# A change to a kernel

A Trainium2 kernel in raw Bass. Each change is traced through the code before it is run; then its result is given, and at the end why.

## The inputs

From the reference program:

~~~python
D_MODEL = 1024
BATCH = 1
SEQ = 256
DEPTH = 4
N_MIXERS = 3
N_LAYERS_A = (DEPTH + 2) // 3
N_LAYERS_B = (DEPTH + 1) // 3
N_LAYERS_C = DEPTH // 3
A_HEADS = 8
A_DK = 128
A_DV = 128
A_QK_W = A_HEADS * A_DK
A_V_W = A_HEADS * A_DV
A_CONV = 4
A_CHUNK = 64
A_IN_W = 2 * A_QK_W + 2 * A_V_W + 2 * A_HEADS
B_DH = 64
B_HEADS = D_MODEL // (2 * B_DH)
B_BLOCK = 128
REL_BUCKETS = 32
REL_MAX_DIST = 128
C_CHUNK = 128
C_HALF = 2 * D_MODEL
C_GROUPS = 8
C_GW = C_HALF // C_GROUPS
N_EXPERTS = 16
N_GROUPS = 4
EXPERTS_PER_GROUP = N_EXPERTS // N_GROUPS
TOP_K = 2
D_EXPERT = 512
DN_ALPHA = (2 * DEPTH) ** 0.25
DN_BETA = (8 * DEPTH) ** -0.25
EPS = 1e-5
kernel_name = "hybrid_deltanet_diffattn_gmlp_groupmoe"
_drawn_inputs = setup_inputs
def setup_inputs(seed: int = 0) -> dict:
    key = jax.random.key(seed)
    ks = iter(jax.random.split(key, 40))
    f32 = jnp.float32
    def nrm(shape, scale):
        return jax.random.normal(next(ks), shape, f32) * scale
    def gain(shape):
        return 1.0 + nrm(shape, 0.02)
    nA, nB, nC = N_LAYERS_A, N_LAYERS_B, N_LAYERS_C
    a_decay = jax.random.uniform(next(ks), (nA, A_HEADS), f32, 1.0, 16.0)
    dt = jnp.exp(jax.random.uniform(next(ks), (nA, A_HEADS), f32, math.log(1e-3), math.log(1e-1)))
    return {
        "x": nrm((BATCH, SEQ, D_MODEL), 1.0),
        "ln_mix_g": gain((DEPTH, D_MODEL)),
        "ln_mix_b": nrm((DEPTH, D_MODEL), 0.02),
        "ln_ffn_g": gain((DEPTH, D_MODEL)),
        "ln_ffn_b": nrm((DEPTH, D_MODEL), 0.02),
        "a_w_in": nrm((nA, D_MODEL, A_IN_W), D_MODEL ** -0.5),
        "a_conv": nrm((nA, A_CONV, 2 * A_QK_W + A_V_W), A_CONV ** -0.5),
        "a_a_log": jnp.log(a_decay),
        "a_dt_bias": dt + jnp.log(-jnp.expm1(-dt)),
        "a_norm_g": gain((nA, A_DV)),
        "a_w_out": nrm((nA, A_V_W, D_MODEL), A_V_W ** -0.5 * DN_BETA),
        "b_w_in": nrm((nB, D_MODEL, 3 * D_MODEL), D_MODEL ** -0.5),
        "b_lambda": nrm((nB, 4, B_DH), 0.1),
        "b_norm_g": gain((nB, 2 * B_DH)),
        "b_w_out": nrm((nB, D_MODEL, D_MODEL), D_MODEL ** -0.5 * DN_BETA),
        "rel_bias": nrm((REL_BUCKETS, B_HEADS), 0.2),
        "c_w_in": nrm((nC, D_MODEL, 2 * C_HALF), D_MODEL ** -0.5),
        "c_ln_g": gain((nC, C_HALF)),
        "c_ln_b": nrm((nC, C_HALF), 0.02),
        "c_w_s": nrm((nC, C_GROUPS, C_CHUNK, C_CHUNK), C_CHUNK ** -0.5),
        "c_b_s": gain((nC, C_GROUPS, C_CHUNK)),
        "c_w_out": nrm((nC, C_HALF, D_MODEL), C_HALF ** -0.5 * DN_BETA),
        "w_router": nrm((D_MODEL, N_EXPERTS), D_MODEL ** -0.5),
        "router_bias": nrm((N_EXPERTS,), 0.01),
        "e_w1": nrm((DEPTH, N_EXPERTS, D_MODEL, D_EXPERT), D_MODEL ** -0.5),
        "e_w3": nrm((DEPTH, N_EXPERTS, D_MODEL, D_EXPERT), D_MODEL ** -0.5),
        "e_w2": nrm((DEPTH, N_EXPERTS, D_EXPERT, D_MODEL), D_EXPERT ** -0.5 * DN_BETA),
    }
def setup_inputs(seed=0):
    import zlib
    import numpy as np
    out = dict(_drawn_inputs(seed))
    spreads = {}
    factors = {'a_norm_g': 2.977, 'b_norm_g': 3.091, 'c_ln_g': 21.365, 'c_ln_b': 46.419, 'c_b_s': 14.085}
    for name, (base, spread) in spreads.items():
        noise = np.random.default_rng([zlib.crc32(name.encode()), seed]).standard_normal(out[name].shape)
        drawn = base * np.exp(spread * noise) if base else spread * noise
        out[name] = __import__('jax').numpy.asarray(drawn.astype(out[name].dtype))
    for name, factor in factors.items():
        out[name] = (out[name] * factor).astype(out[name].dtype)
    return out
~~~

## The kernel

This version passes the check below. Parts that the changes do not touch are left out, as marked.

~~~python
import math
from contextlib import ExitStack
import concourse.bass as bass
from concourse import mybir
F32 = mybir.dt.float32
ACT = mybir.ActivationFunctionType
ALU = mybir.AluOpType
AX = mybir.AxisListType.X
P = 128
D = 1024
SEQ = 256
TT = SEQ // P
KC = D // P
# ... lines 14 to 16 left out
E = 16
# ... lines 18 to 24 left out
BIG = 1e30
LEVELS = 6
CAP = 64
PASS_STEPS = 10
GATHER_STEPS = 3
# ... lines 30 to 35 stand in the diff
C_ID, C_NEG, C_LV, C_IDC, C_CUM, C_BLK, C_TRI, C_CD = 0, 128, 192, 576, 640, 768, 896, 1024
C_IOTA = C_CD + 2 * E
C_FOLD = C_IOTA + 2 * CAP
C_SLOT = C_FOLD + E
Q = 32
# ... lines 41 to 47 left out
class Turns:
    def __init__(self):
        self.count = [0] * 8
        self.at = {}
    def take(self, bank, *key):
        self.at[key] = (bank, self.count[bank])
        self.count[bank] += 1
    def loop(self, key, per_pass, passes):
        self.at[key] = list(self.count)
        self.count = [c + n * passes for c, n in zip(self.count, per_pass)]
def plan(kinds, with_moe, w):
    turns, units = Turns(), []
# ... lines 60 to 62 left out
        for tt in range(TT):
            for g in range(2):
                turns.take(2 + g, "oT", i, tt, g)
        for nh in range(2):
# ... lines 67 to 69 left out
    for k in range(KC):
        turns.take(k, "ht", 0, k)
    turns.take(0, "cols")
    turns.take(1, "relrow")
    for i, kind in enumerate(kinds):
# ... lines 75 to 137 left out
        else:
# ... lines 139 to 150 left out
                turns.take(g % 4, "uT", i, g)
            for nh in range(2):
                for tt in range(TT):
                    turns.take(4 + 2 * tt + nh, "y", i, tt, nh)
# ... lines 155 to 165 stand in the diff
            for k in range(KC):
                turns.take(CG_BANKS[k], "cg", i, k)
            turns.loop(("moe", i), PAIR_TURNS, E // 2)
            units.append(("moe", i))
        if i < len(kinds) - 1:
            for k in range(KC):
                turns.take(k, "ht", 2 * i + 2, k)
    return turns.at, units
# ... lines 174 to 176 left out
def place_units(units):
# ... lines 178 to 180 left out
    def put(key, src, slot, after):
        times[slot] += 2 if src is None and (key[2] < 4 or slot == HALVES) else 1
# ... lines 183 to 185 left out
    for src, last in units:
# ... lines 187 to 197 left out
        for slot, after in soon:
            put((i,) + waiting.pop(0), None, slot, after)
        put((i,) + second, None, COMPACT, ends[ALL_KINDS[i]])
        for slot, after in free[len(soon):] + [(LATE, None)]:
            put((i,) + waiting.pop(0), None, slot, after)
        free = []
        for p in range(E // 2):
            for step, part in enumerate(((0, 1), (2, 3), None, (4,), (5,))):
                if part is None:
# ... lines 207 to 217 left out
def trunk(nc, w, out, kinds=ALL_KINDS, with_moe=True):
    at, units = plan(kinds, with_moe, w)
    loads, where = place_units(units)
    n_layers = len(kinds)
    with ExitStack() as ctx:
        def sb(name, shape):
            return ctx.enter_context(nc.sbuf_tensor(name, shape, F32))
        def sem(name):
            return ctx.enter_context(nc.semaphore(name))
# ... lines 227 to 229 left out
        HT = sb("HT", [P, KC, SEQ])
        gB = sb("gB", [P, D])
        bB = sb("bB", [P, D])
        K_ = sb("consts_sb", [P, C_SB])
        ident = K_[:, C_ID:C_ID + P]
# ... lines 235 to 240 left out
        fold = K_[:, C_FOLD:C_FOLD + E]
# ... lines 242 to 251 left out
        lncols = sb("lncols", [P, P])
# ... lines 253 to 265 left out
        wr = sb("wr", [P, KC, 2 * E])
# ... lines 267 to 278 left out
        before = sb("before", [P, 2, 8 + E])
# ... lines 280 to 292 left out
        EGB, S = view(15360, HEADS, P), view(16384, HEADS, P)
# ... lines 294 to 330 left out
        logitT = work[:, 6144:6144 + SEQ]
# ... lines 332 to 334 left out
        XH = view(0, TT, D)
        rt = view(8192, 8, TT * E)
# ... lines 337 to 351 left out
        bank = [ctx.enter_context(nc.psum_tensor(f"bank{b}", [P, 512], F32)) for b in range(8)]
# ... lines 353 to 364 left out
        toep_in = sem("toep_in")
        cpar_in = sem("cpar_in")
        consts_set = sem("consts_set")
        var_ready = sem("var_ready")
# ... lines 369 to 374 stand in the diff
        spots_ready = sem("spots_ready")
        rows_out = sem("rows_out")
        rows_back = sem("rows_back")
        selb_step = sem("selb_step")
# ... lines 379 to 432 left out
        def wait_data(eng, *key):
            b, n = at[key]
            eng.wait_ge(filled[b], n + 1)
            return bank[b]
        def wait_copy(eng, *key):
            b, n = at[key]
            eng.wait_ge(drained[b], n + 1)
        def reads(j, tt, c, hg):
# ... lines 441 to 446 stand in the diff
        block = ctx.enter_context(nc.Block())
        @block.sync
        def _(sp):
            def load(s, src):
                sp.dma_start(ring[s][:, :, :], src).then_inc(slot_in[s], 16)
            def load_expert(s, i, p, q, skip=()):
                if q < 4:
                    e, m = p * 2 + q // 2, 4 * (q % 2)
                    flat_slot = [x[:, c * 2048:(c + 1) * 2048] for x in pieces[s] for c in range(2 // len(pieces[s]))]
                    parts = [(flat_slot[n], w[name][i, e].rearrange("(p m) n -> p m n", p=P)[:, m:m + 4, :]) for n, name in enumerate(("e_w1", "e_w3"))]
                else:
                    src = w["e_w2"][i, p * 2 + q % 2].rearrange("(p m) n -> p m n", p=P)
                    share = 4 // len(pieces[s])
                    parts = [(piece, src[:, c * share:(c + 1) * share, :]) for c, piece in enumerate(pieces[s])]
                for c, (piece, src) in enumerate(parts):
# ... lines 462 to 465 left out
            def release(last):
                if last[0] == "moe":
                    _, i, p, step = last
                    if p and step == 1:
                        sp.wait_ge(filled[4], at[("moe", i)][4] + p)
                    elif (p, step) == (E // 2 - 1, STEPS):
                        sp.wait_ge(filled[4], at[("moe", i)][4] + E // 2)
                    else:
                        sp.wait_ge(weights_read, p * STEPS + ((STEPS * (E // 2) - 1) * i + step))
                elif last[0] == "gathered":
                    b, n = at[("cg", last[1], KC - 1)]
                    sp.wait_ge(filled[b], n + 1)
                    sp.wait_ge(h_ready, 4 * last[1] + 4)
                else:
                    b, n = at[last]
# ... lines 481 to 485 left out
            for key, src, slot, after in loads:
                if key == 1:
                    sp.wait_ge(rows_for_cols, N_ROWS)
                if after is not None:
                    release(after)
                if after is not None and after[0] == "moe" and after[1] == brought:
# ... lines 492 to 495 left out
                if after is None and slot == LATE:
                    b, n = at["y", key[0], TT - 1, 1]
# ... lines 498 to 521 left out
        last_phase = phases[-1][0]
# ... lines 523 to 525 left out
        def _(pool):
# ... lines 527 to 529 left out
            pool.memset(wr[:, :, E:], 0.0).then_inc(consts_set, 1)
            pool.memset(epsc[:, 0:1], EPS).then_inc(consts_set, 1)
            pool.memset(epsc[:, 1:2], L2EPS).then_inc(consts_set, 1)
            for k in range(KC):
                wait_data(pool, "ht", 0, k)
# ... lines 535 to 537 left out
            def residual(phase, which, i):
# ... lines 539 to 545 left out
                if which and with_moe:
                    pool.wait_ge(spots_ready, i + 1)
                    for n in range(2):
                        for tt in range(TT):
                            pool.indirect_dma_start(choice_rows, bass.IndirectOffsetOnAxis(ap=spots[:, n * TT + tt:n * TT + tt + 1], axis=0),
                                                    XH[:, tt, :], None).then_inc(rows_out, 16)
# ... lines 552 to 554 left out
                if not which:
                    for k in range(KC):
                        wait_data(pool, "ht", phase, k)
                else:
                    pool.wait_ge(xhat_ready, 6 * i + 4)
# ... lines 560 to 618 left out
            for i, kind in enumerate(kinds):
# ... lines 620 to 626 left out
        def _(act):
            own = Chain(act, a_chain)
            a = nc.scalar.activation
            act.dma_start(ident, w["consts"][:, C_ID:C_ID + P]).then_inc(ident_in, 16)
            rows = [(convrows[:, j, :], w["a_conv"][j].rearrange("t (c p) -> (t c) p", p=P)) for j in range(2)]
            for n, name in enumerate(("ln_mix_g", "ln_mix_b")):
                rows.append((mixrows[DEPTH * n:DEPTH * n + DEPTH, :], w[name]))
            for n, name in enumerate(("ln_ffn_g", "ln_ffn_b")):
# ... lines 635 to 648 left out
            small.append((wr[:, :, 0:E], w["w_router"].rearrange("(p k) n -> p k n", p=P)))
# ... lines 650 to 655 left out
            def ht_chunks(phase):
                for k in range(0, KC, 2):
                    ps = wait_data(act, "ht", phase, k)
                    c = (0 if phase % 2 else 2) * 32 + (phase - 1) // 2 * 8 + k
                    emptied(a(HT[:, k, :], ps[:, 0:SEQ], ACT.Identity, scale=lncols[:, c:c + 1],
                              bias=lncols[:, c + 32:c + 33]), "ht", phase, k)
            ln_count = 0
# ... lines 663 to 672 stand in the diff
                    a(rs[:, 0, ts], mv[:, ts, 1], ACT.Sqrt, bias=epsc[:, 0:1]).then_inc(rstd_ready, 1)
            def heads_root(nn, tt):
                ahead(ACT.Sqrt)
                act.wait_ge(ss_ready, 2 * nn + tt + 1)
                a(ssq[:, 2, tt, :], ssq[:, 0, tt, :], ACT.Sqrt, bias=epsc[:, 0:1], scale=1.0 / P).then_inc(rms_ready, 1)
            def heads_out_T(i, tt, dst):
                ps = wait_data(act, "oT", i, tt, 0)
                emptied(a(dst(tt)[:, 0:4, :], wide(ps[:, :]), ACT.Copy), "oT", i, tt, 0)
            def delta(i, j, nn):
                def rates():
                    emptied(a(abr[:, 0:2, :, :].rearrange("p k t h -> p t k h"),
                              wait_data(act, "ab", i)[:, 0:32].rearrange("p (t k h) -> p t k h", t=TT, k=2), ACT.Copy), "ab", i)
                    act.wait_ge(ab_mid, 2 * j + 1)
                    own.link(a(abr[:, 4, :, :], abr[:, 3, :, :], ACT.Exp, scale=-1.0))
                    own.then(a(abr[:, 5, :, :], abr[:, 1, :, :], ACT.Exp, scale=-1.0))
                    own.then(a(abr[:, 4, :, :], abr[:, 4, :, :], ACT.Ln, bias=1.0))
                    a(gsc[:, 7, 0, :], alog[:, j, :], ACT.Exp).then_inc(ab_exp, 1)
                def rel_rows():
                    emptied(a(relrow[:, :], wait_data(act, "relrow")[0:HEADS, 0:TOEP], ACT.Copy), "relrow")
# ... lines 692 to 697 left out
                def tap(c):
# ... lines 699 to 705 left out
                    a(dst, ps[:, 0:SEQ], ACT.Copy, scale=convcols[:, j, 72 + c:73 + c]).then_inc(tap_ready, 1)
                for c in range(17):
# ... lines 708 to 712 left out
                    if c == 9:
                        emptied(a(rateT, wait_data(act, "abq", i)[:, 0:SEQ], ACT.Copy), "abq", i)
                    if c == 13:
                        rates()
                for c in range(16, 24):
# ... lines 718 to 722 left out
                    emptied(a(lnr[n % 2], ps[:, :], ACT.Ln, bias=epsc[:, 1:2]), "ss", i, n)
                    wait_copy(act, "ss", i, n)
                    a(lnr[n % 2], lnr[n % 2], ACT.Exp, scale=-0.5).then_inc(rnorm, 1)
# ... lines 726 to 734 left out
                a(gsc[:, 5, :, :], gsc[:, 3, :, :], ACT.Exp).then_inc(gexp, 1)
                for tt in range(TT):
                    for hg in range(2):
# ... lines 738 to 740 left out
                        a(half(EGB, hg), wide(ps[:, :]), ACT.Exp).then_inc(egb_ready, 1)
# ... lines 742 to 804 left out
            def attention(i, j):
                if j == 0:
                    act.wait_ge(lam_dot, 1)
                    a(lm[:, 2:4], lm[:, 0:2], ACT.Exp).then_inc(lam_exp, 1)
                for c in range(16):
                    ps = wait_data(act, "qkT", i, c)
                    emptied(a((bq, bk)[c // 8][:, c % 8, :], ps[:, 0:SEQ], ACT.Copy, scale=0.125 if c < 8 else 1.0), "qkT", i, c)
                def v_in(tt, nh):
                    emptied(a(Vb[:, tt, nh * 512:(nh + 1) * 512], wait_data(act, "v", i, tt, nh)[:, :], ACT.Copy), "v", i, tt, nh)
                for h in range(HEADS + 2):
                    if h < HEADS:
                        act.wait_ge(nmax, HEADS * j + h + 1)
                        for m in range(2):
                            a(L[h % 2][:, m, 0:P], L[h % 2][:, m, 0:P], ACT.Exp, bias=sm[:, h, m:m + 1], accum_out=sm[:, h, 4 + m:5 + m])
                            ins = a(L[h % 2][:, m, P:TOEP], L[h % 2][:, m, P:TOEP], ACT.Exp, bias=sm[:, h, 2 + m:3 + m], accum_out=sm[:, h, 6 + m:7 + m])
# ... lines 820 to 822 left out
                    if 1 <= h <= HEADS:
# ... lines 824 to 826 left out
                        emptied(a(PT[(h - 1) % 2], ps[:, 0:TOEP], ACT.Copy), "pT", i, h - 1)
                    if h >= 2:
                        g = h - 2
                        emptied(a(bO[:, g, :], wait_data(act, "ob", i, g)[:, 0:SEQ], ACT.Copy), "ob", i, g)
            def gmlp(i, j):
                for k in range(KC):
                    wait_data(act, "ht", 2 * i, k)
# ... lines 834 to 836 left out
                for u in (4, 5, 6, 7, 0, 1, 2, 3):
# ... lines 838 to 841 left out
                    if u == 7:
                        ln_rstd()
                for g in range(0, 8, 2):
                    ps = wait_data(act, "uT", i, g)
                    emptied(a(uT[:, 2 * g:2 * g + 2, :], ps[:, :].rearrange("p (a b) -> p a b", a=2), ACT.Copy), "uT", i, g)
# ... lines 847 to 856 left out
                act.dma_start(bB[:, :], bcast(w[b][i], D)).then_inc(rows_in, 16)
            def toeplitz():
                act.wait_ge(rel_out, 16)
                act.dma_start(flip, w["consts"][:, C_FLIP:C_ALL]).then_inc(toep_in, 16)
                for lo, n, off in ((0, P, P), (P, SEQ, 0)):
# ... lines 862 to 869 stand in the diff
                def pair(it, lead):
                    more = GATHER_STEPS if lead else 0
                    counted = [act.value_load(counts[0:1, bass.ds(it * 2 + j, 1)], min_val=0, max_val=SEQ) for j in range(2)]
                    def turned(j):
                        b = 2 + j
                        act.wait_ge(filled[b], it * 3 + (first[b] + 2))
                        a(hT[j], bank[b][:, SEQ:].rearrange("p (m c) -> p m c", m=4), ACT.Copy).then_inc(drained[b], 1)
                    for j in range(2):
# ... lines 878 to 881 left out
                        a(sil[j][CAP:, :], bank[b][0:CAP, :], ACT.Silu).then_inc(silu_h, 1)
                        with act.If(counted[j] > CAP):
                            with act.Fori(1, PASSES) as n:
                                with act.If(counted[j] > n * Q + Q):
                                    b0 = act.snap(steps_done)
                                    act.wait_ge(baton, b0 + (more + 2))
                                    a(m_sil[CAP:, 0:SEQ], bank[5][0:CAP, 0:SEQ], ACT.Silu).then_inc(baton, 1)
                                    act.wait_ge(baton, b0 + (more + 5))
                                    a(m_turned[:, 0:SEQ + P], bank[6][:, 0:SEQ + P], ACT.Copy).then_inc(baton, 1)
                                    act.wait_ge(baton, b0 + (more + 7))
                                    a(m_y, bank[7][:, :], ACT.Copy).then_inc(baton, 1)
                                    act.reg_add(steps_done, steps_done, PASS_STEPS + more)
                    for j in range(2):
                        if lead or j:
                            turned(j)
                        if lead and j:
                            for k in range(1, KC, 2):
# ... lines 899 to 902 left out
                                emptied(a(xc[:, k, 0:2 * SEQ], ps[:, :], ACT.Identity, scale=lncols[:, c:c + 1], bias=lncols[:, c + 32:c + 33]), "cg", i, k)
                    for j in range(2):
                        b = 2 + j
                        act.wait_ge(filled[b], it * 3 + (first[b] + 3))
                        for nh in range(2):
                            ins = a(y_[CAP * j:CAP * (j + 1), nh * 512:(nh + 1) * 512], bank[b][nh * CAP:(nh + 1) * CAP, :], ACT.Copy)
# ... lines 909 to 916 left out
            for i, kind in enumerate(kinds):
# ... lines 918 to 922 left out
                    attention(i, j)
                    for tt in range(TT):
                        heads_root(nn, tt)
                        heads_out_T(i, tt, lambda n: bOT[:, :, n * P:(n + 1) * P])
                    nn += 1
# ... lines 928 to 936 stand in the diff
                    ln_rstd(TT)
                if 1 in kinds[i + 1:i + 2]:
                    toeplitz()
                if i < n_layers - 1:
                    ht_chunks(2 * i + 2)
        @block.vector
        def _(dve):
            v = nc.vector
            own = Chain(dve, v_chain)
            def ht_chunks(phase):
                for k in range(0 if phase == 0 else 1, KC, 1 if phase == 0 else 2):
                    ps = wait_data(dve, "ht", phase, k)
                    if phase == 0:
                        emptied(v.tensor_copy(HT[:, k, :], ps[:, 0:SEQ]), "ht", phase, k)
                    else:
                        c = (0 if phase % 2 else 2) * 32 + (phase - 1) // 2 * 8 + k
                        emptied(v.tensor_scalar(HT[:, k, :], ps[:, 0:SEQ], lncols[:, c:c + 1], lncols[:, c + 32:c + 33],
                                                ALU.mult, ALU.add), "ht", phase, k)
# ... lines 955 to 966 left out
            def root(ts):
                dve.wait_ge(rstd_ready, rsq)
                c = slice(ts[0], ts[-1] + 1)
# ... lines 970 to 976 left out
            def normalise(phase, tt):
                for kh in range(2):
                    dst = src = H[:, tt, kh * 512:(kh + 1) * 512]
                    ready = xhat_ready
                    if phase % 2:
                        dst = XH[:, tt, kh * 512:(kh + 1) * 512].rearrange("t (k p) -> t k p", p=P)
                        src = H[:, tt, :].rearrange("t (p k) -> t k p", k=KC)[:, 4 * kh:4 * kh + 4, :]
                    elif tt:
                        src, ready = bank[6 + kh][:, :], drained[6 + kh]
                    v.tensor_scalar(dst, src, mv[:, tt, 0:1], rs[:, 3, tt:tt + 1], ALU.subtract, ALU.mult).then_inc(ready, 1)
            def layer_norm(phase):
                i = phase // 2 - 1
                first = at[("moe", i)]
                def bank_stats(tt, nh):
                    b = 4 + 2 * tt + nh
                    dve.wait_ge(filled[b], first[b] + E // 2)
                    if tt == 0:
                        dve.wait_ge(drained[b], first[b] + E // 2 - 1)
                        sl = H[:, 0, nh * 512:(nh + 1) * 512]
                        v.tensor_tensor(sl, bank[b][:, :], sl, ALU.add).then_inc(drained[b], 1)
                        dve.wait_ge(drained[b], first[b] + E // 2)
                        block_stats(H, 0, nh)
                    else:
                        own.then(v.bn_stats(stats[:, tt, 6 * nh:6 * nh + 6], bank[b][:, :]))
# ... lines 1001 to 1007 left out
                if phase == last_phase:
                    dve.wait_ge(rows_in, 32 * len(phases))
                    for tt in range(TT):
                        if tt:
                            root((tt,))
                        for nh in range(2):
                            c = slice(nh * 512, (nh + 1) * 512)
                            src = bank[6 + nh][:, :] if tt else H[:, tt, c]
# ... lines 1016 to 1022 left out
            def add_mixed(i, out_T):
                for tt in range(TT):
                    for nh in range(2):
# ... lines 1026 to 1028 left out
                        wait_copy(dve, "y", i, tt, nh)
                        block_stats(H, tt, nh)
                        if out_T is not None and (tt, nh) == (0, 0):
                            heads_out_T(i, 1, out_T)
                        if nh:
# ... lines 1034 to 1039 stand in the diff
            def heads_sums(X2, tt):
                own.wait()
                v.tensor_reduce(ssq[:, 0, tt, :], X2, AX, ALU.add).then_inc(ss_ready, 1)
            def heads_gain(O_, gain, tt):
                own.then(v.tensor_tensor(O_(tt), O_(tt), gain(tt), ALU.mult))
            def heads_scale(nn, O_, scale, tt):
                dve.wait_ge(rms_ready, 2 * nn + tt + 1)
                own.link(v.reciprocal(ssq[:, 1, tt, :], ssq[:, 2, tt, :]))
                own.link(v.tensor_scalar(ssq[:, 3, tt, :], ssq[:, 1, tt, :], scale, None, ALU.mult))
# ... lines 1049 to 1052 left out
            def delta(i, j, nn):
# ... lines 1054 to 1125 left out
                def inverse(tt):
# ... lines 1127 to 1147 left out
                    for hg in range(2):
                        wait_copy(dve, "R", i, tt, LEVELS - 1, hg)
                        v.tensor_tensor(half(X, hg), half(X, hg), beta(6, tt, slice(4 * hg, 4 * hg + 4)), ALU.mult).then_inc(scaled_rows, 1)
                    for hg in range(2):
                        ps = wait_data(dve, "XF", i, tt, hg)
                        v.tensor_tensor(half(Tig, hg), chunked(ps[:, 0:256]), beta(4, tt, slice(4 * hg, 4 * hg + 4)), ALU.mult).then_inc(tig_ready, 1)
# ... lines 1154 to 1248 left out
            def route(i):
                wait_copy(dve, "rt", i)
# ... lines 1251 to 1284 left out
            def experts(i, nres):
# ... lines 1286 to 1297 left out
                def pair_x(g):
                    sl = x_[:, 4 * g:4 * g + 4, :]
                    v.tensor_tensor(sl, bank[g][:, :].rearrange("p (k c) -> p k c", k=4),
                                    lncols[:, g_col + 4 * g:g_col + 4 * g + 4].unsqueeze(2).to_broadcast([P, 4, 2 * CAP]), ALU.mult).then_inc(x_scaled, 1)
# ... lines 1302 to 1347 left out
                def scattered(s):
                    for b in range(4, 8):
                        dve.wait_ge(drained[b], s + first[b])
                        dve.wait_ge(filled[b], s + (first[b] + 1))
                        v.tensor_tensor(part(b), bank[b][:, :], part(b), ALU.add).then_inc(drained[b], 1)
                def pair(it, lead):
# ... lines 1354 to 1383 left out
                    for j in range(2):
# ... lines 1385 to 1391 left out
                        v.tensor_tensor(by_m(h_[j]), bank[b][CAP:, :], sil[j][CAP:, :], ALU.mult).then_inc(drained[b], 1)
# ... lines 1393 to 1398 left out
                        with dve.If(counted[j] > CAP):
                            with dve.Fori(1, PASSES) as n:
                                with dve.If(counted[j] > n * Q + Q):
# ... lines 1402 to 1404 left out
                                    if lead:
                                        dve.wait_ge(baton, b0 + 2)
                                        v.tensor_tensor(m_x, bank[4][:, 0:SEQ].rearrange("p (k c) -> p k c", k=KC), columns(g_col, Q), ALU.mult).then_inc(baton, 1)
# ... lines 1408 to 1410 left out
                                    v.tensor_tensor(by_m(m_h[:, 0:SEQ]), bank[5][CAP:, 0:SEQ], m_sil[CAP:, 0:SEQ], ALU.mult).then_inc(baton, 1)
# ... lines 1412 to 1417 left out
                    if lead:
                        for k in range(0, KC, 2):
# ... lines 1420 to 1422 left out
                            emptied(v.tensor_scalar(xc[:, k, 0:2 * SEQ], ps[:, :], lncols[:, g_col + k:g_col + k + 1],
                                                    lncols[:, b_col + k:b_col + k + 1], ALU.mult, ALU.add), "cg", i, k)
# ... lines 1425 to 1441 left out
            ht_chunks(0)
            ps = wait_data(dve, "cols")
            v.tensor_copy(lncols[:, 64:], ps[:, 64:P])
            v.tensor_copy(lncols[:, 0:64].rearrange("p (r k) -> p k r", k=KC), ps[:, 400:464].rearrange("p (k r) -> p k r", k=KC))
# ... lines 1446 to 1451 left out
            for i, kind in enumerate(kinds):
# ... lines 1453 to 1469 left out
                            heads_out_T(i, 0, out_T)
                    nn += 1
                else:
                    gmlp(i, j)
# ... lines 1474 to 1481 stand in the diff
                    layer_norm(2 * i + 2)
                    nres += 1
                if i < n_layers - 1:
                    ht_chunks(2 * i + 2)
        @block.tensor
        def _(pe):
            mm, tr = nc.tensor.matmul, nc.tensor.transpose
            unit_n = 0
            def fill(*key):
                b, n = at[key]
                if n:
                    pe.wait_ge(drained[b], n)
                return bank[b]
            def done(ins, *key):
                ins.then_inc(filled[at[key][0]], 1)
# ... lines 1497 to 1503 left out
            def ht_chunks(phase):
                if phase and phase % 2 == 0:
                    i = phase // 2 - 1
                    for tt, ks in ((0, range(6)), (1, range(6)), (0, (6, 7)), (1, (6, 7))):
                        for k in ks:
                            if tt == 0:
                                pe.wait_ge(xhat_ready, 6 * i + 5 + k // 4)
                                fill("ht", phase, k)
                            elif k % 4 == 0:
                                b = 6 + k // 4
                                pe.wait_ge(drained[b], at[("moe", i)][b] + E // 2)
                            ins = tr(bank[k][:, tt * P:(tt + 1) * P], H[:, tt, k * P:(k + 1) * P], ident)
                            if tt == TT - 1:
                                done(ins, "ht", phase, k)
                    return
                src = XH if phase % 2 else H
                pss = [fill("ht", phase, k) for k in range(KC)]
                for tt in range(TT):
                    if phase == 0:
                        pe.wait_ge(x_ready[tt], 16)
                    for k in range(KC):
                        if phase and k % 4 == 0:
                            pe.wait_ge(xhat_ready, 6 * (phase // 2) + 2 * tt + k // 4 + 1)
# ... lines 1527 to 1532 stand in the diff
                        wait_copy(pe, "ht", phase, k)
                    ins = mm(dst[:, 0:SEQ], wt[:, k, n * P:(n + 1) * P], HT[:, k, :], start=k == 0, stop=k == KC - 1)
                return ins
            def toks(dst, wt, tt, phase=None):
                for k in range(KC):
                    if phase is not None:
                        wait_copy(pe, "ht", phase, k)
                    ins = mm(dst[:, :], HT[:, k, tt * P:(tt + 1) * P], wt[:, k, :], start=k == 0, stop=k == KC - 1)
                return ins
            def turn_out(i, nn, tt, heads):
                pe.wait_ge(o_ready, 2 * nn + tt + 1)
                for g in range(2):
                    ps = fill("oT", i, tt, g)
                    for h in range(4 * g, 4 * g + 4):
                        ins = tr(ps[:, (h % 4) * P:(h % 4 + 1) * P], heads(h, tt), ident)
                    done(ins, "oT", i, tt, g)
            def heads_out(i, nn, heads, turned):
                wts = [next_unit(), None]
                for tt in range(TT):
                    for nh in range(2):
                        if (tt, nh) == (0, 1):
                            wts[1] = next_unit()
                        ps = fill("y", i, tt, nh)
                        for h in range(HEADS):
                            if nh == 0 and h % 4 == 0:
# ... lines 1558 to 1563 stand in the diff
                def rates():
                    pe.wait_ge(params_in, N_PARAMS)
                    ps = fill("abq", i)
                    for k in range(KC):
                        q = slice(Q * (k % 4), Q * (k % 4) + 16)
                        ins = mm(ps[q, 0:SEQ], wab[:, j, k, :], HT[:, k, :], start=k < 4, stop=k >= 4, skip_group_check=True)
                    done(ins, "abq", i)
                def fold_rates():
                    pe.wait_ge(masks_in, 16)
                    ps = fill("ab", i)
                    wait_copy(pe, "abq", i)
                    for tt in range(TT):
                        ins = mm(ps[:, tt * E:(tt + 1) * E], rateT[:, tt * P:(tt + 1) * P], fold, start=True, stop=True)
                    done(ins, "ab", i)
                for u in range(6):
                    wt = next_unit()
                    for c in range(4 * u, 4 * u + 4):
                        if (i, u) == (0, 0):
                            pe.wait_ge(first_in[c], 16)
                        done(rows(fill("conv", i, c), wt, c % 4, None if c else 2 * i), "conv", i, c)
                        if c >= 16:
                            n = c - 16
                            ps = fill("ss", i, n)
                            pe.wait_ge(squares, 8 * j + n + 1)
                            done(mm(ps[:, :], ones[:, :], sq[n % 2], start=True, stop=True), "ss", i, n)
                    if u == 1 and i == 0:
                        pe.wait_ge(params_in, N_PARAMS)
                        done(mm(fill("relrow")[0:HEADS, 0:TOEP], rel33[:, :], onehot, start=True, stop=True), "relrow")
# ... lines 1592 to 1595 left out
                ps = fill("G", i)
# ... lines 1597 to 1599 left out
                done(ins, "G", i)
                def prologue(tt, between):
                    ts = slice(tt * P, (tt + 1) * P)
                    for hg in range(2):
                        ps = fill("GB", i, tt, hg)
                        for h in range(4 * hg, 4 * hg + 4):
                            ins = mm(ps[:, (h % 4) * P:(h % 4 + 1) * P], abr[:, 7, tt, h:h + 1].to_broadcast([P, P]), cum, start=True, stop=True)
                        done(ins, "GB", i, tt, hg)
                    pe.wait_ge(qk_normed, 8 * j + 8)
                    for key, right in (("kk", kT), ("qk", qT)):
                        ps = fill(key, i, tt)
                        for h in range(HEADS):
                            for c in range(2):
                                cs = slice(tt * P + CHUNK * c, tt * P + CHUNK * (c + 1))
                                ins = mm(ps[rows_of(c), h * CHUNK:(h + 1) * CHUNK], kT[:, h, cs], right[:, h, cs], start=True, stop=True)
                        done(ins, key, i, tt)
# ... lines 1616 to 1728 left out
            def attention(i, j):
# ... lines 1730 to 1757 left out
                for h in range(HEADS):
# ... lines 1759 to 1764 left out
                    ps = fill("pT", i, h)
                    pe.wait_ge(pa_ready, HEADS * j + h + 1)
                    for b in range(3):
                        ins = tr(ps[:, b * P:(b + 1) * P], PA[h % 2][:, b * P:(b + 1) * P], ident)
                    done(ins, "pT", i, h)
# ... lines 1770 to 1775 left out
            def gmlp(i, j):
                for u in (4, 5, 6, 7, 0, 1, 2, 3):
                    wt = next_unit()
                    for tt in range(TT):
                        done(toks(fill("z", i, u, tt), wt, tt, 2 * i if (u, tt) == (4, 0) else None), "z", i, u, tt)
                    if u == 7:
                        pe.wait_ge(cpar_in, 48)
                        for g in range(2):
                            ps = fill("wsT", i, g)
                            for n in range(4):
                                ins = tr(ps[:, n * P:(n + 1) * P], ws[:, 4 * g + n, :], ident)
                            done(ins, "wsT", i, g)
                for g in range(2):
                    wait_copy(pe, "wsT", i, g)
                for tt in range(TT):
                    pe.wait_ge(v_ln, 2 * j + tt + 1)
                    for g2 in range(4):
                        ps = fill("mix", i, tt, g2)
                        for g in (2 * g2, 2 * g2 + 1):
                            ins = mm(ps[:, (g % 2) * 256:(g % 2 + 1) * 256], wsT[:, g, :], v_[:, tt, g * 256:(g + 1) * 256], start=True, stop=True)
                        done(ins, "mix", i, tt, g2)
# ... lines 1797 to 1799 left out
                for g in range(8):
                    ps = fill("uT", i, g)
                    for n in range(2):
                        for tt in range(TT):
                            c = n * SEQ + tt * P
                            ins = tr(ps[:, c:c + P], u_[:, tt, (2 * g + n) * P:(2 * g + n + 1) * P], ident)
                    done(ins, "uT", i, g)
                for g in range(8):
                    wait_copy(pe, "uT", i, g)
                for nh in range(2):
                    pss = [fill("y", i, tt, nh) for tt in range(TT)]
# ... lines 1811 to 1830 stand in the diff
                mm(ps[:, 0:2 * E], tri, rt[:, 7, :], start=True, stop=False, skip_group_check=True)
                mm(ps[:, E:3 * E], ones[:, :], mask[0].unsqueeze(1).to_broadcast([P, 2, E]), start=False, stop=False, skip_group_check=True)
                done(mm(ps[:, 2 * E:3 * E], ones[:, :], mask[1], start=False, stop=True, skip_group_check=True), "rank", i)
                def gather(g):
                    for k in range(4):
                        for tt in range(TT):
                            ins = mm(bank[g][:, k * 2 * CAP:(k + 1) * 2 * CAP], XH[:, tt, (4 * g + k) * P:(4 * g + k + 1) * P], sel[:, tt, :],
# ... lines 1838 to 1840 left out
                def up(b, x, w1, w3, second_weights, later=None, then=None):
                    for k in range(KC):
                        if k == KC // 2:
                            second_weights()
                        if later is not None and k == then[0]:
                            later(*then[1:])
                        for lo, wt in ((0, w1), (CAP, w3)):
                            ins = mm(bank[b][lo:lo + CAP, :], x[:, k, :], wt[k], start=k == 0, stop=k == KC - 1, skip_group_check=True)
                            head = ins if k + lo == 0 else head
                    return head, ins
                def turn(b, h):
                    for m in range(4):
                        c = SEQ + m * CAP
                        ins = tr(bank[b][:, c:c + CAP], h[CAP:, m * P:(m + 1) * P], ident[CAP:, CAP:])
                        head = ins if m == 0 else head
                    return head, ins
                def narrow_up(b, x, w1, w3):
                    for k in range(KC):
                        for g in range(4):
                            ins = mm(bank[b][Q * g:Q * (g + 1), 0:SEQ], x[:, k, :], (w1, w3)[g // 2][k][:, g % 2 * SEQ:(g % 2 + 1) * SEQ],
                                     start=k == 0, stop=k == KC - 1, skip_group_check=True)
                    return ins
                def narrow_turn(b):
                    for tt in range(TT):
                        tr(bank[b][:, tt * P:(tt + 1) * P], m_selg[:, tt, :], ident)
                    for m in range(4):
                        for half in range(2):
                            ins = mm(bank[b][CAP * half:CAP * (half + 1), SEQ + Q * m:SEQ + Q * (m + 1)], m_h[CAP:, CAP * m:CAP * (m + 1)],
                                     ident[CAP:, CAP + Q * half:CAP + Q * (half + 1)], start=True, stop=True, skip_group_check=True)
                    return ins
                def narrow_down(b, w2):
                    h = m_turned[:, SEQ:SEQ + P].rearrange("p (m c) -> p m c", m=4)
                    for m in range(4):
                        for nh in range(2):
                            g = 2 * nh + m % 2
                            ins = mm(bank[b][Q * g:Q * (g + 1), :], h[:, m, :], w2[m][:, nh * 512:(nh + 1) * 512],
                                     start=m < 2, stop=m >= 2, skip_group_check=True)
                    return ins
                def down(b, h, w2, ms=range(4)):
                    for m in ms:
                        for nh in range(2):
                            ins = mm(bank[b][nh * CAP:(nh + 1) * CAP, :], h[:, m, :], w2[m][:, nh * 512:(nh + 1) * 512],
# ... lines 1883 to 1897 left out
                def scatter(s, last_wait=None, onto_h=()):
# ... lines 1899 to 1903 left out
                    for tt in range(TT):
                        for nh in range(2):
                            b = 4 + 2 * tt + nh
                            pe.wait_ge(drained[b], s + first[b])
                            if b == 7 and last_wait is not None:
                                last_wait(3, 1)
                            mm(bank[b][:, :], selgT[:, tt * P:(tt + 1) * P], y_[:, nh * 512:(nh + 1) * 512], start=tt not in onto_h, stop=True,
                               skip_group_check=tt in onto_h).then_inc(filled[b], 1)
# ... lines 1912 to 1922 left out
                def pair(it, lead):
# ... lines 1924 to 1927 left out
                    def pass_free(b, j):
                        if j and not lead:
                            pe.wait_ge(drained[b], it + first[b])
                        elif lead:
                            pe.wait_ge(drained[b], at[("cg", i, b - 4)][1])
                        else:
                            pe.wait_ge(drained[b], it + (first[b] - 1))
                    def second_half():
                        wait_copy(pe, "first", i, 1)
# ... lines 1937 to 2020 left out
            ht_chunks(0)
            pe.wait_ge(rows_for_cols, N_ROWS)
            pe.wait_ge(consts_set, 5)
            ps = fill("cols")
            tr(ps[:, 64:P], lnrows[:, :], ident[64:, 64:])
            for k in range(KC):
                tr(ps[:, 400 + 8 * k:408 + 8 * k], mixrows[:, k::KC], ident[0:2 * DEPTH, 0:2 * DEPTH])
            for j in range(2):
                tr(ps[:, P * (j + 1):P * (j + 1) + 96], convrows[:, j, :], ident[0:96, 0:96])
            done(tr(ps[:, 384:392], bsrow[:, :], ident[0:HEADS, 0:HEADS]), "cols")
            nn = 0
            for i, kind in enumerate(kinds):
# ... lines 2033 to 2036 left out
                elif kind == 1:
                    attention(i, j)
                    heads = lambda h, tt: bO[:, h, tt * P:(tt + 1) * P]
                    turn_out(i, nn, 0, heads)
                    heads_out(i, nn, heads, lambda h, tt: bOT[:, h, tt * P:(tt + 1) * P])
# ... lines 2042 to 2049 stand in the diff
                    ht_chunks(2 * i + 2)
N_PARAMS = 16 * 14
N_ROWS = 16 * 7
def constants():
    import numpy as np
# ... lines 2055 to 2098 left out
~~~

## The check

Each version is built for the chip and then run in the instruction-level simulator with its race detector on. The run must end, and the outputs must be finite and agree with the reference within bounds. A version can fail by a data race, a semaphore race, a deadlock, NaN or inf, wrong values, a read of memory that it has not written, or a refusal by the build. The simulator fills memory that was never written with NaN and refuses most reads of bytes that still belong to an earlier tile. The race detector takes semaphore waits and drains, with what follows from them, as order. Queue order serves between TensorE's matmuls and transposes, except in the row-tile case below; on another engine it does not order a compute instruction's write after an earlier compute instruction's read, whatever the distance. It also counts as data races, when nothing orders them, two engines on one PSUM bank and 32-partition quadrant, reads included; two matmuls from different row tiles of one tiling mode into one bank and quadrant; and two Pool instructions in which different Q7 cores both read or both write the same 16 partitions, the cores being counted from each operand's start partition. A wait on an engine's compute instruction covers its earlier compute instructions. Most reads of SBUF or PSUM bytes last written under another tensor's name are refused, padding included.

## Change 1, to the kernel above

~~~diff
--- before.py
+++ after.py
@@ -30,6 +30,10 @@
 PAIR_TURNS = (0, 0, 3, 3, 1, 1, 1, 1)
 CG_BANKS = (4, 5, 6, 7, 0, 1, 4, 5)
 XC = 2 * SEQ + CAP
+HT_BANKS = 6
+TURN_ORDER = (2, 3, 0, 1, 4, 5, 6, 7)
+READ_ORDER = (2, 3, 4, 5, 0, 6, 1, 7)
+TURNED_BY = {2: 1, 3: 2, 4: 5, 5: 6, 0: 7, 6: 7, 1: 8, 7: 8}
 STEPS = 4
 REL_BUCKETS = 32
 TOEP = 384
@@ -155,11 +159,11 @@
                 for kh in range(2):
                     unit(wout[kh * 1024:(kh + 1) * 1024, nh * 512:(nh + 1) * 512].rearrange("(k p) n -> p k n", p=P),
                          ("y", i, TT - 1, nh))
-        for k in range(KC):
+        for k in range(HT_BANKS):
             turns.take(k, "ht", 2 * i + 1, k)
         if with_moe:
-            turns.take(2, "rtq", i)
-            turns.take(0, "rt", i)
+            turns.take(6, "rtq", i)
+            turns.take(7, "rt", i)
             turns.take(1, "rank", i)
             for n in range(2):
                 turns.take(n, "first", i, n)
@@ -369,6 +373,10 @@
         rstd_ready = sem("rstd_ready")
         xhat_ready = sem("xhat_ready")
         h_ready = sem("h_ready")
+        turned_first = sem("turned_first")
+        ht_first = sem("ht_first")
+        rtq_first = sem("rtq_first")
+        logit_first = sem("logit_first")
         mask_ready = sem("mask_ready")
         sel_ready = sem("sel_ready")
         spread_set = sem("spread_set")
@@ -441,6 +449,9 @@
             return 6 * j + 2 * (2 * tt + c - 1) + hg + 1
         def emptied(ins, *key):
             ins.then_inc(drained[at[key][0]], 1)
+        def turned_at(k, tt):
+            c = k // HT_BANKS * SEQ + tt * P
+            return bank[k % HT_BANKS][:, c:c + P]
         choice_rows = nc.dram_tensor("choice_rows", [2 * SEQ, D], F32, kind="Internal").ap()
         scratch = nc.dram_tensor("toeplitz_rows", [HEADS, TOEP], F32, kind="Internal").ap()
         lnp = {1: ("ln_mix_g", "ln_mix_b"), 0: ("ln_ffn_g", "ln_ffn_b")}
@@ -663,10 +674,26 @@
             def ahead(func):
                 own.link(a(warm[:, :], epsc[:, 0:1], func))
             rsq = 0
-            def ln_rstd(parts=1):
+            def first_half(i):
+                for k in READ_ORDER:
+                    c = KC * i + k
+                    act.wait_ge(turned_first, KC * i + TURNED_BY[k])
+                    a(HT[:, k, 0:P], turned_at(k, 0), ACT.Identity, scale=lncols[:, c:c + 1], bias=lncols[:, c + 32:c + 33]).then_inc(ht_first, 1)
+                act.wait_ge(rtq_first, i + 1)
+                a(logitT[:, 0:P], bank[at["rtq", i][0]][:, 0:P], ACT.Copy).then_inc(logit_first, 1)
+            def second_half(i):
+                for k in (2, 4, 0, 6):
+                    wait_data(act, "ht", 2 * i + 1, k % HT_BANKS)
+                    c = KC * i + k
+                    ins = a(HT[:, k, P:], turned_at(k, 1), ACT.Identity, scale=lncols[:, c:c + 1], bias=lncols[:, c + 32:c + 33])
+                    if k:
+                        emptied(ins, "ht", 2 * i + 1, k % HT_BANKS)
+            def ln_rstd(parts=1, between=None):
                 nonlocal rsq
                 ahead(ACT.Sqrt)
                 for n in range(parts):
+                    if n and between is not None:
+                        between()
                     ts = slice(n, n + 1) if parts == TT else slice(0, TT)
                     rsq += 1
                     act.wait_ge(var_ready, rsq)
@@ -862,8 +889,7 @@
                     act.dma_start(TBr.rearrange("p (h k) -> p h k", h=HEADS)[:, :, lo:lo + n],
                                   bass.AP(tensor=scratch.tensor, offset=off, ap=[[1, P], [TOEP, HEADS], [1, n]])).then_inc(toep_in, 16)
             def experts(i):
-                ahead(ACT.Exp)
-                emptied(a(logitT, wait_data(act, "rtq", i)[:, 0:SEQ], ACT.Copy), "rtq", i)
+                emptied(a(logitT[:, P:], wait_data(act, "rtq", i)[:, P:SEQ], ACT.Copy), "rtq", i)
                 emptied(a(rt[:, 0, :], wait_data(act, "rt", i)[:, 0:TT * E], ACT.Exp, scale=-1.0), "rt", i)
                 wait_copy(act, "rank", i)
                 first = at[("moe", i)]
@@ -928,9 +954,9 @@
                 else:
                     gmlp(i, j)
                 rows_load(2 * i + 1, 1, i)
-                ln_rstd(TT)
-                if 2 * i + 1 != last_phase:
-                    ht_chunks(2 * i + 1)
+                ln_rstd(TT, lambda: first_half(i))
+                ahead(ACT.Exp)
+                second_half(i)
                 if with_moe:
                     experts(i)
                     rows_load(2 * i + 2, 0, i)
@@ -1034,6 +1060,13 @@
                             aggregate((tt,), 2)
                             root((tt,))
                             normalise(2 * i + 1, tt)
+            def second_half(i):
+                for k in (3, 5, 1, 7):
+                    wait_data(dve, "ht", 2 * i + 1, k % HT_BANKS)
+                    c = KC * i + k
+                    ins = v.tensor_scalar(HT[:, k, P:], turned_at(k, 1), lncols[:, c:c + 1], lncols[:, c + 32:c + 33], ALU.mult, ALU.add)
+                    if k != 1:
+                        emptied(ins, "ht", 2 * i + 1, k % HT_BANKS)
             def heads_squares(O_, X2, tt):
                 own.wait()
                 own.then(v.tensor_tensor(X2, O_(tt), O_(tt), ALU.mult))
@@ -1474,8 +1507,7 @@
                     out_T = None
                 dve.wait_ge(h_ready, 2 * nres)
                 add_mixed(i, out_T)
-                if 2 * i + 1 != last_phase:
-                    ht_chunks(2 * i + 1)
+                second_half(i)
                 nres += 1
                 if with_moe:
                     experts(i, nres)
@@ -1527,6 +1559,20 @@
                         ins = tr(pss[k][:, tt * P:(tt + 1) * P], src[:, tt, k * P:(k + 1) * P], ident)
                         if tt == TT - 1:
                             done(ins, "ht", phase, k)
+            def first_turns(i):
+                for k in TURN_ORDER:
+                    if k < HT_BANKS:
+                        fill("ht", 2 * i + 1, k)
+                    if k in (2, 4):
+                        pe.wait_ge(xhat_ready, 6 * i + k // 4 + 1)
+                    tr(turned_at(k, 0), XH[:, 0, k * P:(k + 1) * P], ident).then_inc(turned_first, 1)
+            def second_turns(i):
+                for k in TURN_ORDER:
+                    if k in (2, 4):
+                        pe.wait_ge(xhat_ready, 6 * i + 2 + k // 4 + 1)
+                    ins = tr(turned_at(k, 1), XH[:, 1, k * P:(k + 1) * P], ident)
+                    if k > 1:
+                        done(ins, "ht", 2 * i + 1, k % HT_BANKS)
             def rows(dst, wt, n, phase=None):
                 for k in range(KC):
                     if phase is not None:
@@ -1558,6 +1604,8 @@
                                 wait_copy(pe, "oT", i, tt, h // 4)
                             if (tt, nh, h) == (0, 1, 4):
                                 turn_out(i, nn, 1, heads)
+                            if (tt, nh, h) == (1, 1, 4):
+                                first_turns(i)
                             ins = mm(ps[:, :], turned(h, tt), wts[nh][:, h, :], start=h == 0, stop=h == HEADS - 1)
                         done(ins, "y", i, tt, nh)
             def delta(i, j, nn):
@@ -1811,20 +1859,30 @@
                     wts = [next_unit(), next_unit()]
                     for tt in range(TT):
                         for k in range(16):
+                            if (nh, tt, k) == (1, 1, 11):
+                                first_turns(i)
                             ins = mm(pss[tt][:, :], uT[:, k, tt * P:(tt + 1) * P], wts[k // 8][:, k % 8, :], start=k == 0, stop=k == 15)
                         done(ins, "y", i, tt, nh)
             def experts(i):
                 ps = fill("rtq", i)
-                for k in range(KC):
-                    wait_copy(pe, "ht", 2 * i + 1, k)
-                    q = slice(2 * E * (k % 4), 2 * E * (k % 4 + 1))
-                    ins = mm(ps[q, 0:SEQ], wr[:, k, :], HT[:, k, :], start=k < 4, stop=k >= 4, skip_group_check=True)
-                done(ins, "rtq", i)
-                ps = fill("rt", i)
+                def scores(tt, ks):
+                    for n, k in enumerate(ks):
+                        if tt:
+                            wait_copy(pe, "ht", 2 * i + 1, k % HT_BANKS)
+                        q = slice(2 * E * (k % 4), 2 * E * (k % 4 + 1))
+                        ins = mm(ps[q, tt * P:(tt + 1) * P], wr[:, k, :], HT[:, k, tt * P:(tt + 1) * P], start=n < 4, stop=n >= 4, skip_group_check=True)
+                    return ins
+                def turned_scores(tt):
+                    return mm(pt[:, tt * E:(tt + 1) * E], logitT[:, tt * P:(tt + 1) * P], fold, start=True, stop=True)
+                pe.wait_ge(ht_first, KC * (i + 1))
+                scores(0, range(KC)).then_inc(rtq_first, 1)
+                pt = fill("rt", i)
+                pe.wait_ge(logit_first, i + 1)
+                turned_scores(0)
+                second_turns(i)
+                done(scores(1, READ_ORDER), "rtq", i)
                 wait_copy(pe, "rtq", i)
-                for tt in range(TT):
-                    ins = mm(ps[:, tt * E:(tt + 1) * E], logitT[:, tt * P:(tt + 1) * P], fold, start=True, stop=True)
-                done(ins, "rt", i)
+                done(turned_scores(1), "rt", i)
                 ps = fill("rank", i)
                 pe.wait_ge(mask_ready, i + 1)
                 mask = [rt[:, 7, tt * E:(tt + 1) * E] for tt in range(TT)]
@@ -2042,8 +2100,6 @@
                     nn += 1
                 else:
                     gmlp(i, j)
-                if 2 * i + 1 != last_phase:
-                    ht_chunks(2 * i + 1)
                 if with_moe:
                     experts(i)
                 if i < n_layers - 1:
~~~

### Trace

1. Hunks, in order.
 - Constants: `HT_BANKS = 6`, `TURN_ORDER`, `READ_ORDER`, `TURNED_BY`.
 - `plan`: odd-phase "ht" takes banks 0..5; "rtq" moves from bank 2 to 6, "rt" from 0 to 7.
 - Four semaphores: `turned_first`, `ht_first`, `rtq_first`, `logit_first`.
 - `turned_at(k, tt)`: bank k%6, columns k//6*256+tt*128.
 - Act: `first_half`, `second_half`, and `ln_rstd` with `between`. `experts` copies only `logitT[:, P:]`; `ahead(ACT.Exp)` moves out; the call sequence changes.
 - Vector: `second_half` replaces the odd `ht_chunks`.
 - Tensor: `first_turns` inside the last y group, `second_turns` in `experts`, scores split by `tt`, odd `ht_chunks` removed.

2. Layout. For k=0..5, tt 0/1 gives columns 0:128 and 128:256 of banks 0..5. k=6 gives bank 0, columns 256:384 and 384:512; k=7 the same in bank 1. The last column is 512, so all fit one bank and no two transposes overlap. Bank 6 holds rtq and bank 7 rt, each [.., 0:256] or less.

3. Does Act ever read a bank that TensorE is still writing in the first half? `turned_first` rises in the order 2,3,0,1,4,5,6,7, so the counts are 2→1, 3→2, 0→3, 1→4, 4→5, 5→6, 6→7, 7→8. Bank 0 takes k=0 (3) and k=6 (7), and `TURNED_BY` has 0:7, 6:7. Bank 1 takes 1 (4) and 7 (8), and it has 1:8, 7:8. The others match their own counts. For i=3 the wait for k=2 is 24+1, after 24 from three layers. The increments ride on the transposes themselves, which complete in order by the Trainium skill's page "TensorE: Matmul & The Clock Gate". No shared bank is read early.

4. Are banks free for `first_turns`? `fill("ht", 2i+1, k)` runs for k<6 before that bank's first transpose; k=6 and 7 reuse banks 0 and 1, already obtained. Banks 4 and 5 were y(i,0,0) and y(i,0,1). In `heads_out` at (1,1,4), both groups are done and the open group is y(1,1), bank 7. In `gmlp` at (1,1,11), y(0,0), y(1,0), y(0,1) are done and bank 7 is again the open one. Transposes in banks 0..5 cannot clear bits of bank 7, since the zero region is one bank.

5. Can TensorE, stopped inside y(1,1), block its own supplier? It waits for `xhat_ready` 6i+1 and 6i+2. Vector's `add_mixed` at tt=0 consumes y(0,0) and y(0,1), then `aggregate((tt,), 2)`, `root((tt,))`, `normalise`. `heads_out_T(i, 1, ...)` in it needs oT of tt=1, filled by `turn_out(i, nn, 1, heads)` at (0,1,4), earlier. `root` needs Act's first `rstd_ready`; Act issues it at n=0 of `ln_rstd(TT)`, before `between()`. Act's heads_out_T for tt=1 comes earlier and has the same supplier. Nothing printed in this chain needs y(1,1). The body of `rows_load` is partly left out. No cycle appears.

6. The rest of the chain. Act in `first_half` waits for eight transposes, then `rtq_first`. TensorE finishes y(1,1), then `fill("rtq")` waits for drained[6], given by Vector's addition of y(1,0). That addition follows the tt=0 normalise and needs no second rstd. TensorE waits `ht_first` 8(i+1), runs scores(0), raises `rtq_first`. `fill("rt")` waits for Vector draining y(1,1), which also precedes the tt=1 root. Act copies and raises `logit_first`, then goes to n=1, var_ready, rstd. TensorE then runs `turned_scores(0)` and waits `xhat_ready` 6i+3 and 6i+4, which Vector gives after that rstd. No cycle.

7. Bank 6 and scores. In scores(0), k=0..3 start quadrants 0..3 and 4..7 stop them, columns 0:128. Act reads those columns after the last matmul, and TensorE does not write bank 6 again until past `logit_first`. Does the changed order in scores(1) start every quadrant? `READ_ORDER` mod 4 is 2,3,0,1,0,2,1,3: the first four cover all quadrants with start, the last four stop 0,2,1,3. Start clears bits only, and the tt=0 data has been copied anyway. All operands have K=128, so there are no row tiles. Correct sums.

8. Second half. `second_turns` writes columns in banks whose first-half reads are covered by `ht_first` at 8(i+1). `done` for k>1 gives exactly one fill to banks 2,3,4,5, then 0 by k=6 and 1 by k=7. Act reads k=2,4,0,6, banks 2,4,0,0; Vector reads 3,5,1,7, banks 3,5,1,1. The banks are disjoint. For k=0 the wait is on bank 0's fill, raised after k=6, so no TensorE write is left there. Drains: Act skips k=0 and signals at 6; Vector skips 1 and signals at 7. One drain per taken turn; the signal on the later instruction covers the earlier read.

9. `HT`. Act overwrites all eight tt=0 chunks, the odd ones formerly written by Vector. The mixer's TensorE reads come before the transposes in the queue and `turned_first` is TensorE's, so reads and, through them, the older writes are ordered. scores(0) waits `ht_first`; scores(1) waits drained of bank k%6, and for k=0 or 1 that signal follows the 6 or 7 write. In the next `ht_chunks`, writes follow TensorE's fill and thus the scores.

10. Columns and values. `c = KC*i + k` equals the old `(phase - 1)//2*8 + k` for odd phases, bias at +32. Act's view of `lncols` follows Vector through xhat_ready and TensorE. The transposed `XH` chunks match kh: k=2 waits for the first half of tt=0, k=4 for the second; in `TURN_ORDER` 0 and 1 follow 2, and 5,6,7 follow 4.

11. `logitT[:, 0:P]` is now written earlier, in `work` 6144:6272. Could a mixer operand still live there? `rtq_first` comes after every y matmul, and the scores waited on Vector's drain of y(1,0) and on Act's own `ht_first`, so earlier reads by those three are behind. Pool's use of that range is in lines left out. TensorE reads the first half after `logit_first` and the second after drained[6]. `turned_scores(0)` and (1) use columns 0:16 and 16:32 of bank 7; Act reads them only after the final `done`.

12. Leftover keys: `ht` with odd phase and k of 6 or 7. Pool's printed loops are for phase 0 and, under `if not which`, for the even phases (`rows_load(2 * i + 2, 0, i)`); with `with_moe` the odd ones wait on `spots_ready` and return. The printed odd calls on Act, Vector and TensorE are removed. `cg`, `rank` and `first` take turns through `at`, so their counts follow the new banks. `pt` is bound before `turned_scores` is called. `gmlp`'s bare `ln_rstd()` has `between=None`. The new operands are fp32 PSUM reads by Act and Vector, legal on both.

13. Weighing. No printed line gives a fault. The riskiest access is the Act read of banks 0 and 1, shared by two chunks, closed by `TURNED_BY` 7 and 8 and by `pe.wait_ge(ht_first, KC * (i + 1))`. What remains open is in omitted lines: Pool's use of `work`, and any other use of odd "ht" keys. The forecast is that the version passes.

Verdict before the run: it passes the check (chance of passing: 84 in 100).

### Result

The version passed the check.

## Why change 1 passed

A near version failed with a data race:

~~~text
PsumBankConflict: PSUM bank conflict (core 0): Activation READ(bank0) and the earlier PE WRITE(bank0) both use PSUM bank 0, partitions 0-31, and nothing orders them: the earlier instruction is PE instruction #956 and engine Activation is only synchronized with PE instructions through #950.
Prior Instruction I-9057 :  PE Matmult out=[dt.float32@bank0_set+256:[[512, 128], [1, 128]]] in=[dt.float32@consts_sb_set:[[1240, 128], [1, 128]], dt.float32@work_set+768:[[18432, 128], [1, 128]]] start_tensor_calc=True stop_tensor_calc=True is_transpose=True tile_size=(128, 128) tile_position=(0, 0)  update:S[turned_first]++1
[cut]
~~~

From that version to this one (the hunks that bear on the fault; 2 others are left out):

~~~diff
--- before.py
+++ after.py
@@ -32,6 +32,7 @@
 XC = 2 * SEQ + CAP
 HT_BANKS = 6
-SECOND_TURNS = (2, 3, 0, 1, 4, 5, 6, 7)
-SECOND_READS = (2, 3, 4, 5, 0, 6, 1, 7)
+TURN_ORDER = (2, 3, 0, 1, 4, 5, 6, 7)
+READ_ORDER = (2, 3, 4, 5, 0, 6, 1, 7)
+TURNED_BY = {2: 1, 3: 2, 4: 5, 5: 6, 0: 7, 6: 7, 1: 8, 7: 8}
 STEPS = 4
 REL_BUCKETS = 32
@@ -675,12 +676,12 @@
             rsq = 0
             def first_half(i):
-                for k in range(KC):
+                for k in READ_ORDER:
                     c = KC * i + k
-                    act.wait_ge(turned_first, KC * i + k + 1)
+                    act.wait_ge(turned_first, KC * i + TURNED_BY[k])
                     a(HT[:, k, 0:P], turned_at(k, 0), ACT.Identity, scale=lncols[:, c:c + 1], bias=lncols[:, c + 32:c + 33]).then_inc(ht_first, 1)
                 act.wait_ge(rtq_first, i + 1)
                 a(logitT[:, 0:P], bank[at["rtq", i][0]][:, 0:P], ACT.Copy).then_inc(logit_first, 1)
             def second_half(i):
-                for k in SECOND_READS[0::2]:
+                for k in (2, 4, 0, 6):
                     wait_data(act, "ht", 2 * i + 1, k % HT_BANKS)
                     c = KC * i + k
@@ -1560,12 +1561,12 @@
                             done(ins, "ht", phase, k)
             def first_turns(i):
-                for k in range(KC):
+                for k in TURN_ORDER:
                     if k < HT_BANKS:
                         fill("ht", 2 * i + 1, k)
-                    if k % 4 == 0:
+                    if k in (2, 4):
                         pe.wait_ge(xhat_ready, 6 * i + k // 4 + 1)
                     tr(turned_at(k, 0), XH[:, 0, k * P:(k + 1) * P], ident).then_inc(turned_first, 1)
             def second_turns(i):
-                for k in SECOND_TURNS:
+                for k in TURN_ORDER:
                     if k in (2, 4):
                         pe.wait_ge(xhat_ready, 6 * i + 2 + k // 4 + 1)
~~~

The place most easily broken is bank 0 (and bank 1), which now holds two chunks: `turned_at(k, tt)` puts k=0 and k=6 in bank 0, and k=1 and k=7 in bank 1. While Act reads chunk 0, TensorE may still be transposing chunk 6 into other columns of the same bank. The rule, stated by the check and by the Trainium skill's PSUM page, goes by bank and quadrant, not by address.

`act.wait_ge(turned_first, KC * i + TURNED_BY[k])` keeps it right. In `TURN_ORDER` chunk 6 is the seventh transpose and chunk 7 the eighth; `TURNED_BY` gives 7 for k=0 and 6, and 8 for k=1 and 7, so each bank is read only after its last transpose of that half.

The near version waited `KC * i + k + 1` with transposes in order 0 to 7. Its read of k=0 needed only the first. The message shows that: Act reads bank0, PE instruction #956 writes bank0 at offset +256 (chunk 6, from `work_set+768`), and Act is synchronized only through #950, six instructions earlier. In `second_half` the fill of banks 0 and 1 is raised by chunks 6 and 7 (`if k > 1`), which protects that half in both versions.

The trace in hindsight. The forecast was right. Step 3 decided it: it recounted `TURNED_BY` against `TURN_ORDER` and found banks 0 and 1 read only after chunks 6 and 7. Step 8 closed the same risk for the second half. Steps 5, 11 and 12 rested partly on left-out lines: the body of `rows_load`, Pool's use of `work`, and other uses of odd "ht" keys. The pass settles these for the simulator only; a run on a chip is not run.

To carry over. When two chunks are packed into one PSUM bank, check that every reader on another engine waits for every TensorE write into that bank and quadrant that does not itself wait for the read, not merely for the write of its own columns.
